# One transformer step: modulated norms, two attention mixes, gated merge, feed-forward

A Trainium2 kernel in Tile, and a series of changes to it. Each change is traced through the code, then its result is given.

The kernel runs one layer for two streams of 128 tokens, with every large weight matrix but `w_ada` cut into half-tile steps collected in `wsteps`. For each pair of steps `prep` loads weights into a `raw` tile, and for each step it splits half of them into a high and a low part in two `gen` tiles, up to `LA = 4` steps ahead; `mm3`, or the same three lines in `start_tile` and `split_unit`, adds three matmuls per product into PSUM. Attention, gates, the query and key norms and most modulation loads and transposes hang on step numbers through `at`, `pre_at` and `ex`, and `run` emits them between the weight steps; `norm2` and `norm2_T` run inside `split_unit`. Tile derives the semaphores from tile accesses, and a tile's slot is reused once its last reader is done. Activations stay in SBUF through the up and down projections, and only the final residual `x1` goes out as the two `y` outputs.

## The inputs

The reference program's inputs, by name, type and shape:

~~~text
x_prompt: float32 [1, 128, 2048]
x_sample: float32 [1, 128, 2048]
cache_a_k: float32 [1, 1, 128, 2, 128]
cache_a_v: float32 [1, 1, 128, 2, 128]
cache_b_k: float32 [1, 1, 128, 8, 128]
cache_b_v: float32 [1, 1, 128, 8, 128]
c: float32 [1, 2048]
c_ctx: float32 [2048]
norm1_w: float32 [1, 2048]
norm2_w: float32 [1, 2048]
w_ada: float32 [1, 2048, 12288]
b_ada: float32 [1, 12288]
w_in: float32 [1, 2048, 8704]
q_norm_a: float32 [1, 128]
k_norm_a: float32 [1, 128]
q_norm_b: float32 [1, 128]
k_norm_b: float32 [1, 128]
sink_a: float32 [1, 8]
rpb_b: float32 [1, 8, 15, 31]
w_br_a: float32 [1, 1024, 2048]
w_br_b: float32 [1, 1024, 2048]
w_out: float32 [1, 2048, 2048]
w_up: float32 [1, 2048, 8192]
w_down: float32 [1, 8192, 2048]
~~~

## The kernel

This version passes the check below.

~~~python
from contextlib import ExitStack
import numpy as np
import concourse.bass as bass
import concourse.tile as tile
from concourse import mybir
from concourse._compat import with_exitstack
from concourse.masks import make_identity
F32 = mybir.dt.float32
F32R = mybir.dt.float32r
AF = mybir.ActivationFunctionType
OP = mybir.AluOpType
AX = mybir.AxisListType
P = 128
D = 2048
KC = D // P
HD = 128
NH = 8
GRID_W = 64
NA_COLS = 16
DFF = 8192
EPS = 1e-6
NEG = -1e30
SCALE = HD ** -0.5
RAW = 5
GEN = 37
LA = 4
G1_AT, G1_GAP, G1_KIND = 110, 2, "P"
SS_AT, SS_GAP = 72, 3.7
G2_KIND = "V"
START_AT = (1, 2, 3, 4)
COL = {"qA": 0, "kvA": 1024, "qB": 1536, "kB": 2560, "vB": 3584, "gA": 4608, "gB": 6656}
@with_exitstack
def tile_hybrid_step(ctx: ExitStack, tc: tile.TileContext, a):
    nc = tc.nc
    ctx.enter_context(tc.manual_schedule())
    cp = ctx.enter_context(tc.tile_pool(name="consts", bufs=1))
    rawp = ctx.enter_context(tc.tile_pool(name="raw", bufs=RAW))
    gp = ctx.enter_context(tc.tile_pool(name="gen", bufs=GEN))
    sp = ctx.enter_context(tc.tile_pool(name="small", bufs=6))
    pacc = ctx.enter_context(tc.tile_pool(name="pacc", bufs=4, space=bass.MemoryType.PSUM))
    paux = ctx.enter_context(tc.tile_pool(name="paux", bufs=4, space=bass.MemoryType.PSUM))
    act, dve, pe, pool, sync = nc.scalar, nc.vector, nc.tensor, nc.gpsimd, nc.sync
    def G(name, dt=F32):
        return gp.tile([P, 1024], dt, name=name, tag="g")
    def SM(n, name):
        return sp.tile([P, 32], F32, name=name, tag="s", bufs=24)[:, :n]
    def bank(name, pool_=None):
        return (pool_ or paux).tile([P, 512], F32, name=name, tag="b")
    def copy(out, in_):
        act.activation(out, in_, AF.Copy)
    def split(hi, lo, full):
        copy(hi, full)
        dve.tensor_tensor(lo, full, hi.bitcast(F32), op=OP.subtract)
    ident = cp.tile([P, P], F32, name="ident")
    make_identity(nc, ident)
    xin = [a["x_prompt"][0], a["x_sample"][0]]
    xs = [[G(f"x{s}{h}") for h in range(2)] for s in range(2)]
    def load_xs(s):
        for h in range(2):
            sync.dma_start(xs[s][h], xin[s][:, 1024 * h:1024 * h + 1024])
    load_xs(0)
    rows1 = cp.tile([P, P], F32, name="rows1")
    rows2 = cp.tile([32, P], F32, name="rows2")
    sync.dma_start(rows1[0:16, :], a["c_ctx"].rearrange("(k p) -> k p", p=P))
    sync.dma_start(rows1[16:32, :], a["c"][0].rearrange("(k p) -> k p", p=P))
    sync.dma_start(rows1[32:128, :], a["b_ada"][0].rearrange("(k p) -> k p", p=P))
    sync.dma_start(rows2[0:16, :], a["norm1_w"][0].rearrange("(k p) -> k p", p=P))
    sync.dma_start(rows2[16:32, :], a["norm2_w"][0].rearrange("(k p) -> k p", p=P))
    load_xs(1)
    pw = cp.tile([P, 64], F32, name="pw")
    pool.memset(pw, -0.5)
    def rsqrt(out, in_, add):
        n = in_.shape[-1]
        t = SM(n, "rs")
        pool.tensor_scalar(t, in_, add, None, op0=OP.add)
        pool.tensor_tensor(out, t, pw[:, :n], op=OP.pow)
    sel = cp.tile([P, 2], F32, name="sel")
    dve.tensor_reduce(sel, ident.rearrange("p (j m) -> p m j", m=32)[:, 0:2, :], axis=AX.X, op=OP.add)
    sel2 = cp.tile([P, 2, P], F32R, name="sel2")
    for s in range(2):
        dve.tensor_copy(sel2[:, s, :], sel[:, s:s + 1].to_broadcast([P, P]))
    ones = cp.tile([P, P], F32R, name="ones")
    dve.tensor_scalar(ones, ident, 0.0, 1.0, op0=OP.mult, op1=OP.add)
    rx = []
    def stats(s):
        ss, ms, r = SM(2, "ss"), SM(1, "ms"), SM(1, "r")
        act.activation(G("junk"), xs[s][0], AF.Square, accum_out=ss[:, 0:1])
        sq = G("junk")
        dve.tensor_tensor(sq, xs[s][1], xs[s][1], op=OP.mult)
        dve.tensor_reduce(ss[:, 1:2], sq, axis=AX.X, op=OP.add)
        dve.tensor_scalar(ms, ss[:, 0:1], ss[:, 1:2], 1.0 / D, op0=OP.add, op1=OP.mult)
        rsqrt(r, ms, EPS)
        rx.append(r)
    stats(0)
    ps = bank("ps_rows")
    pe.transpose(ps[:, 0:128], rows1, ident)
    pe.transpose(ps[:, 128:160], rows2, ident[0:32, 0:32])
    colT = cp.tile([P, 160], F32, name="colT")
    dve.tensor_copy(colT, ps[:, 0:160])
    baT = colT[:, 32:128].rearrange("p (a k) -> p a k", k=KC)
    nwT = colT[:, 128:160].rearrange("p (a k) -> p a k", k=KC)
    sg = SM(32, "sg")
    act.activation(sg, colT[:, 0:32], AF.Sigmoid)
    cpad = cp.tile([P, KC, 32], F32, name="cpad")
    dve.memset(cpad, 0.0)
    dve.tensor_tensor(cpad[:, :, 0:2].rearrange("p k s -> p s k"),
                      colT[:, 0:32].rearrange("p (s k) -> p s k", s=2),
                      sg.rearrange("p (s k) -> p s k", s=2), op=OP.mult)
    stats(1)
    def raw_tile(src, name):
        t = rawp.tile([P, 4, 512], F32, name=name, tag="raw")
        sync.dma_start(t, src)
        return t
    def wsrc(w, k0, c0):
        return w[k0 * P:(k0 + 4) * P, c0:c0 + 512].rearrange("(k p) n -> p k n", p=P)
    wsteps = []
    cal = {}
    def at(i, fn):
        cal.setdefault(i, []).append(fn)
    pre = {}
    def add_w(src, mm, key, parts=None):
        box = {}
        for half in range(2):
            wsteps.append({"src": src, "half": half, "mm": mm, "box": box, "key": key, "i": len(wsteps), "parts": parts})
    def prep(st):
        box, half = st["box"], st["half"]
        if half == 0:
            box["raw"] = rawp.tile([P, 2048], F32, name="wraw", tag="raw")
            nk = 2 if st["parts"] else 4
            sync.dma_start(box["raw"].rearrange("p (k n) -> p k n", k=nk), st["src"])
        hi, lo = (t.rearrange("p (k n) -> p k n", k=2) for t in (G("wH", F32R), G("wL", F32R)))
        if st["parts"]:
            full = box["raw"].rearrange("p (k h n) -> p k h n", k=2, h=2)[:, :, half, :]
        else:
            full = box["raw"].rearrange("p (k n) -> p k n", k=4)[:, 2 * half:2 * half + 2, :]
        split(hi, lo, full)
        st["hl"] = (hi, lo)
    prep_next = [0]
    def prep_to(end):
        while prep_next[0] < min(len(wsteps), end):
            prep(wsteps[prep_next[0]])
            prep_next[0] += 1
    def run(la):
        for st in wsteps:
            for j in sorted(j for j in pre if j <= st["i"]):
                for fn in pre.pop(j):
                    fn()
            prep_to(st["i"] + la + 1)
            st["mm"](st)
            st["hl"] = None
            for fn in cal.pop(st["i"], []):
                fn()
    def mm3(acc, stat, st, first, last, order=(0, 1)):
        wh, wl = st["hl"]
        for k in range(2):
            kk = 2 * st["half"] + k
            for tb in order:
                sh, sl = stat(kk, tb)
                f, l = first and k == 0, last and k == 1
                pe.matmul(acc[tb], sh, wh[:, k, :], start=f, stop=False)
                pe.matmul(acc[tb], sh, wl[:, k, :], start=False, stop=False)
                pe.matmul(acc[tb], sl, wh[:, k, :], start=False, stop=l)
    w_ada = a["w_ada"][0]
    def ada_load(box, part, c0, kq, pair):
        t = rawp.tile([P, 2048], F32, name="araw", tag="raw")
        k0 = 4 * kq * P
        if pair:
            w = w_ada[k0:k0 + 4 * P, part * D:(part + 2) * D].rearrange("(k p) (w n) -> p k w n", p=P, w=2)
            for w2 in range(2):
                sync.dma_start(t.rearrange("p (k w n) -> p k w n", k=4, w=2)[:, :, w2, :], w[:, :, w2, c0:c0 + 256])
        else:
            sync.dma_start(t.rearrange("p (k n) -> p k n", k=4), wsrc(w_ada, 4 * kq, part * D + c0))
        box[kq] = t.rearrange("p (k n) -> p k n", k=4)
    def ada_mm(box, kq):
        raw = box.pop(kq)
        if kq == 0:
            box["ps"] = bank("ps_ada")
        for j in range(4):
            pe.matmul(box["ps"][32 * j:32 * j + 32, :], cpad[:, 4 * kq + j, :], raw[:, j, :],
                      start=kq == 0, stop=kq == 3, tile_position=(0, 32 * j))
    def ada_evac(box):
        box["S"] = sp.tile([P, 512], F32, name="S", tag="S", bufs=2)
        copy(box["S"], box.pop("ps"))
    mod = {}
    def ada_cols(box, nsub, c):
        if nsub not in mod:
            mod[nsub] = (cp.tile([P, KC, 2], F32, name=f"shT{nsub}"), cp.tile([P, KC, 2], F32, name=f"scT{nsub}"))
        shT, scT = mod[nsub]
        ps = bank("ps_sel")
        for i in range(4):
            pe.matmul(ps[:, 2 * i:2 * i + 2], box["S"][:, i * P:(i + 1) * P], sel, start=True, stop=True)
        k2 = slice(2 * c, 2 * c + 2)
        pv = ps[:, 0:8].rearrange("p (w k s) -> p w k s", w=2, s=2)
        for w, dst in ((1, scT), (0, shT)):
            b = baT[:, 3 * nsub + w, k2].unsqueeze(2).to_broadcast([P, 2, 2])
            dve.tensor_tensor(dst[:, k2, :], pv[:, w], b, op=OP.add)
        dve.scalar_tensor_tensor(scT[:, k2, :], scT[:, k2, :], 1.0,
                                 nwT[:, nsub, k2].unsqueeze(2).to_broadcast([P, 2, 2]), op0=OP.add, op1=OP.mult)
    hH, hL = [None] * 4, [None] * 4
    def make_h(c):
        shT, scT = mod[0]
        g = c // 2
        if c % 2 == 0:
            hH[g], hL[g] = (G(f"h{x}{g}", F32R).rearrange("p (k s t) -> p k s t", k=4, s=2) for x in "HL")
        for k in range(2):
            for s in range(2):
                kk, kg = 2 * c + k, 2 * (c % 2) + k
                v = xnT[g][:, kg, s, :]
                if s:
                    dve.tensor_scalar(v, v, scT[:, kk, s:s + 1], shT[:, kk, s:s + 1], op0=OP.mult, op1=OP.add)
                else:
                    act.activation(v, v, AF.Identity, scale=scT[:, kk, s:s + 1], bias=shT[:, kk, s:s + 1])
        k2 = slice(2 * (c % 2), 2 * (c % 2) + 2)
        split(hH[g][:, k2], hL[g][:, k2], xnT[g][:, k2])
    def h_stat(g):
        return lambda kk, tb: (hH[g][:, kk, tb, :], hL[g][:, kk, tb, :])
    xnT = [G(f"xnT{g}").rearrange("p (k s t) -> p k s t", k=4, s=2) for g in range(4)]
    def x_T(s, gs):
        for g in gs:
            xg = xs[s][g // 2][:, 512 * (g % 2):512 * (g % 2) + 512]
            if g % 2:
                act.activation(xg, xg, AF.Copy, scale=rx[s])
            else:
                dve.tensor_scalar(xg, xg, rx[s], None, op0=OP.mult)
            ps = bank("ps_xn")
            for k in range(4):
                pe.transpose(ps[:, k * P:(k + 1) * P], xg[:, k * P:(k + 1) * P], ident)
            psv = ps.rearrange("p (k t) -> p k t", k=4)
            if g % 2:
                copy(xnT[g][:, :, s, :], psv)
            else:
                dve.tensor_copy(xnT[g][:, :, s, :], psv)
    w_in = a["w_in"][0]
    first_units = [("qA", 0), ("qA", 1), ("kvA", 0), ("qB", 0), ("qB", 1), ("kB", 0), ("kB", 1), ("vB", 0)]
    late_units = [("vB", 1)]
    units = {}
    def start_tile(n, c):
        def mm(st):
            u = first_units[2 * n + st["half"]]
            acc = [bank("acc", pacc) for _ in range(2)]
            wh, wl = st["hl"]
            g = c // 2
            for k in range(2):
                kg = 2 * (c % 2) + k
                for tb in range(2):
                    sh, sl = hH[g][:, kg, tb, :], hL[g][:, kg, tb, :]
                    pe.matmul(acc[tb], sh, wh[:, k, :], start=k == 0, stop=False)
                    pe.matmul(acc[tb], sh, wl[:, k, :], start=False, stop=False)
                    pe.matmul(acc[tb], sl, wh[:, k, :], start=False, stop=k == 1)
            if c == 0:
                units[u] = G(f"u_{u[0]}{u[1]}").rearrange("p (s n) -> p s n", s=2)
            for tb in range(2):
                if c == 0:
                    copy(units[u][:, tb, :], acc[tb])
                else:
                    dve.tensor_tensor(units[u][:, tb, :], units[u][:, tb, :], acc[tb], op=OP.add)
        add_w(w_in[2 * c * P:(2 * c + 2) * P, 1024 * n:1024 * n + 1024].rearrange("(k p) n -> p k n", p=P), mm,
              (first_units[2 * n], first_units[2 * n + 1]), parts=True)
    def pre_at(i, fn):
        pre.setdefault(i, []).append(fn)
    def chain(box, c):
        ada_evac(box)
        ada_cols(box, 0, c)
        make_h(c)
    first = []
    for c in range(8):
        box = {}
        for kq in range(4):
            i = 8 * (c - 1) + START_AT[kq]
            if c:
                pre_at(max(i - 2, 1), lambda box=box, c=c, kq=kq: ada_load(box, 0, 256 * c, kq, True))
                at(i, lambda box=box, kq=kq: ada_mm(box, kq))
            else:
                first.append(lambda box=box, kq=kq: ada_mm(box, kq))
                ada_load(box, 0, 0, kq, True)
        if c:
            at(8 * (c - 1) + START_AT[3], lambda box=box, c=c: ada_evac(box))
            at(8 * (c - 1) + START_AT[3] + 1, lambda box=box, c=c: (ada_cols(box, 0, c), make_h(c)))
        else:
            first.insert(0, lambda: x_T(0, range(4)))
            first.insert(2, lambda: x_T(1, [0]))
            for g in range(1, 4):
                at(g, lambda g=g: x_T(1, [g]))
            first.append(lambda box=box, c=c: chain(box, c))
            for f in first[:-1]:
                pre_at(0, f)
            pre_at(0, first[-1])
    for c in range(8):
        for n in range(4):
            start_tile(n, c)
    def unit(w, c0, ktiles, stat, evac, key, order="both"):
        box = {}
        n = len(ktiles)
        for j, k0 in enumerate(ktiles):
            def mm(st, j=j):
                if j == 0 and st["half"] == 0:
                    box["acc"] = [bank("acc", pacc) for _ in range(2)]
                mm3(box["acc"], stat(j), st, j == 0 and st["half"] == 0, j == n - 1 and st["half"] == 1)
                if j == n - 1 and st["half"] == 1:
                    evac(box["acc"])
            add_w(wsrc(w, k0, c0), mm, key)
    def unit_raw(u):
        def evac(acc):
            units[u] = G(f"u_{u[0]}{u[1]}").rearrange("p (s n) -> p s n", s=2)
            for tb in range(2):
                copy(units[u][:, tb, :], acc[tb])
        return evac
    for u in late_units:
        unit(w_in, COL[u[0]] + 512 * u[1], [0, 4, 8, 12], h_stat, unit_raw(u), u)
    gates = {}
    sig_from = [10 ** 9]
    def unit_gate(u):
        def evac(acc):
            gates[u] = G(f"g_{u[0]}{u[1]}").rearrange("p (s n) -> p s n", s=2)
            for tb in range(2):
                act.activation(gates[u][:, tb, :], acc[tb], AF.Sigmoid if u in direct else AF.Copy)
        return evac
    direct = {("gA", 1), ("gA", 2), ("gA", 3)}
    for u in [("gB", n) for n in range(4)] + [("gA", n) for n in range(4)]:
        unit(w_in, COL[u[0]] + 512 * u[1], [0, 4, 8, 12], h_stat, unit_gate(u), u)
    def end_of(key):
        last = [st["i"] for st in wsteps if st["key"] == key]
        if not last:
            last = [st["i"] for st in wsteps if isinstance(st["key"][0], tuple) and st["key"][st["half"]] == key]
        return max(last)
    K2 = {}
    def load_consts():
        K2["rc"] = cp.tile([P, 2, 4, 32], F32, name="rope")
        sync.dma_start(K2["rc"].rearrange("p a b c -> p (a b c)"), a["rope"])
        wb = cp.tile([P, 4, HD], F32, name="wb")
        for n, name in enumerate(("q_norm_a", "k_norm_a", "q_norm_b", "k_norm_b")):
            sync.dma_start(wb[:, n, :], a[name][0].partition_broadcast(P))
        dve.tensor_scalar(wb, wb, float(HD) ** 0.5, None, op0=OP.mult)
        K2["wb"] = {"qA": wb[:, 0, :], "kvA": wb[:, 1, :], "qB": wb[:, 2, :], "kB": wb[:, 3, :]}
        sk = cp.tile([P, 2, NH], F32, name="sink")
        sync.dma_start(sk[:, 0, :], a["sink_a"][0].partition_broadcast(P))
        dve.tensor_scalar(sk[:, 1, :], sk[:, 0, :], -1.0, None, op0=OP.mult)
        K2["sink"], K2["nsink"] = sk[:, 0, :], sk[:, 1, :]
        ca = G("cacheA").rearrange("p (a h d) -> p a h d", a=4, h=2)
        sync.dma_start(ca[:, 0], a["cache_a_k"][0, 0])
        sync.dma_start(ca[:, 1], a["cache_a_v"][0, 0])
        cbk, cbv = (G(n).rearrange("p (h d) -> p h d", h=NH) for n in ("cbk", "cbv"))
        sync.dma_start(cbk, a["cache_b_k"][0, 0])
        sync.dma_start(cbv, a["cache_b_v"][0, 0])
        K2["ca"], K2["cbk"], K2["cbv"] = ca, cbk, cbv
    def load_bias():
        rev = G("rev").rearrange("p (h r c) -> p h r c", h=NH, r=2)
        rpb = a["rpb_b"]
        nr, ncol = rpb.shape[2], rpb.shape[3]
        for r in range(2):
            for r2 in range(2):
                off = rpb.offset + (r2 - r + nr // 2) * ncol + ncol // 2 - (GRID_W - 1)
                src = bass.AP(tensor=rpb.tensor, offset=off, ap=[[1, GRID_W], [nr * ncol, NH], [1, GRID_W]])
                sync.dma_start(rev[r * GRID_W:(r + 1) * GRID_W, :, r2, :], src)
        J = cp.tile([P, P], F32, name="J")
        pool.memset(J, 0.0)
        for r in range(2):
            pool.affine_select(J, J, [[1, P]], OP.not_equal, 1.0, base=1 - GRID_W - 2 * GRID_W * r, channel_multiplier=1)
        K2["rev"], K2["J"] = rev.rearrange("p h r c -> p (h r c)"), J
    def turn_bias():
        bias = G("bias").rearrange("p (h r c) -> p h r c", h=NH, r=2)
        for i in range(2):
            ps = bank("ps_bias")
            pe.matmul(ps, K2["J"], K2["rev"][:, i * 512:(i + 1) * 512], start=True, stop=True)
            copy(bias[:, 4 * i:4 * i + 4].rearrange("p h r c -> p (h r c)"), ps)
        del K2["rev"]
        for r in range(2):
            q = slice(r * GRID_W, (r + 1) * GRID_W)
            for r2 in range(2):
                n = GRID_W - NA_COLS
                v = bias[q, :, r2, 0:n]
                pool.affine_select(v, v, [[0, NH], [1, n]], OP.is_ge, NEG, base=NA_COLS // 2, channel_multiplier=-1)
                v = bias[q, :, r2, NA_COLS:]
                pool.affine_select(v, v, [[0, NH], [-1, n]], OP.is_ge, NEG, base=NA_COLS // 2 - 1 - NA_COLS,
                                   channel_multiplier=1)
        K2["bias"] = bias.rearrange("p h r c -> p h (r c)")
    def cache_T():
        ca, cbk = K2["ca"], K2["cbk"]
        ps = bank("ps_cT")
        for h in range(2):
            pe.transpose(ps[:, h * P:(h + 1) * P], ca[:, 0, h, :], ident)
        copy(ca[:, 2:4].rearrange("p a h d -> p (a h d)")[:, 0:256], ps[:, 0:256])
        K2["kTcA"] = ca[:, 2]
        t = G("kTcB").rearrange("p (h d) -> p h d", h=NH)
        for g in range(2):
            ps = bank("ps_cT")
            for h in range(4):
                pe.transpose(ps[:, h * P:(h + 1) * P], cbk[:, 4 * g + h, :], ident)
            copy(t[:, 4 * g:4 * g + 4, :].rearrange("p h d -> p (h d)"), ps)
        K2["kTcB"] = t
    at(44, load_consts)
    at(46, load_bias)
    at(56, turn_bias)
    at(54, cache_T)
    T = {}
    def qk_post(u, nh):
        name = u[0]
        raw = units[u]
        x4 = raw.rearrange("p s (h d) -> p s h d", d=HD)[:, :, 0:nh, :]
        sq = G("sq").rearrange("p (s h d) -> p s h d", s=2, d=HD)[:, :, 0:nh, :]
        for s in range(2):
            act.activation(sq[:, s].rearrange("p h d -> p (h d)"), raw[:, s, 0:nh * HD], AF.Square)
        ssq, r = SM(2 * nh, "ssq"), SM(2 * nh, "rq")
        dve.tensor_reduce(ssq.rearrange("p (s h) -> p s h", s=2), sq, axis=AX.X, op=OP.add)
        rsqrt(r, ssq, HD * EPS)
        w = K2["wb"][name]
        for s in range(2):
            for h in range(nh):
                dve.scalar_tensor_tensor(x4[:, s, h, :], x4[:, s, h, :], r[:, s * nh + h:s * nh + h + 1], w,
                                         op0=OP.mult, op1=OP.mult)
        if name in ("qA", "kvA"):
            rc = K2["rc"]
            y = x4[:, 1].rearrange("p h (b c) -> p h b c", c=32)
            t2 = sq[:, 0].rearrange("p h (b c) -> p h b c", c=32)
            for h in range(nh):
                dve.tensor_tensor(t2[:, h, 0::2, :], y[:, h, 1::2, :], rc[:, 1, 0::2, :], op=OP.mult)
                dve.tensor_tensor(t2[:, h, 1::2, :], y[:, h, 0::2, :], rc[:, 1, 1::2, :], op=OP.mult)
            cosb = rc[:, 0].rearrange("p b c -> p (b c)").unsqueeze(1).to_broadcast([P, nh, HD])
            dve.tensor_tensor(x4[:, 1], x4[:, 1], cosb, op=OP.mult)
            dve.tensor_tensor(x4[:, 1], x4[:, 1], sq[:, 0], op=OP.add)
        if name == "kvA":
            pool.dma_start(a["new_a_k"][0, 0].rearrange("t h d -> t (h d)"), raw[:, 0, 0:256])
            pool.dma_start(a["new_a_v"][0, 0].rearrange("t h d -> t (h d)"), raw[:, 0, 256:512])
        if name == "kB":
            pool.dma_start(a["new_b_k"][0, 0, :, 4 * u[1]:4 * u[1] + 4, :].rearrange("t h d -> t (h d)"), raw[:, 0, :])
    def qk_T(u, nh):
        x4 = units[u].rearrange("p s (h d) -> p s h d", d=HD)
        t = G(f"T_{u[0]}{u[1]}").rearrange("p (s h d) -> p s h d", s=2, d=HD)
        for s in range(2):
            ps = bank("ps_qT")
            for h in range(nh):
                pe.transpose(ps[:, h * P:(h + 1) * P], x4[:, s, h, :], ident)
            copy(t[:, s, 0:nh, :].rearrange("p h d -> p (h d)"), ps[:, 0:nh * P])
        T[u] = t
    def v_out(u):
        pool.dma_start(a["new_b_v"][0, 0, :, 4 * u[1]:4 * u[1] + 4, :].rearrange("t h d -> t (h d)"), units[u][:, 0, :])
    e0 = end_of(("vB", 0))
    post_at = {("kvA", 0): e0 - 4, ("qA", 0): e0 - 2, ("qA", 1): e0 + 1, ("kB", 0): e0 + 4, ("qB", 0): e0 + 7,
               ("kB", 1): e0 + 10, ("qB", 1): e0 + 13}
    for u, nh in ((("kvA", 0), 2), (("qA", 0), 4), (("qA", 1), 4), (("kB", 0), 4), (("qB", 0), 4), (("kB", 1), 4), (("qB", 1), 4)):
        e = post_at[u]
        at(e, lambda u=u, nh=nh: qk_post(u, nh))
        at(e + 5, lambda u=u, nh=nh: qk_T(u, nh))
    for n in range(2):
        at(end_of(("vB", n)), lambda n=n: v_out(("vB", n)))
    oH, oL = {}, {}
    def att_job(mix, s, g):
        st = {}
        nb = 1 + s
        nk = P * nb
        def kT(h, b):
            if mix == "A":
                return T["kvA", 0][:, s, g, :] if b == 0 else K2["kTcA"][:, g, :]
            return T["kB", g][:, s, h, :] if b == 0 else K2["kTcB"][:, 4 * g + h, :]
        def v(h, b):
            if mix == "A":
                return units["kvA", 0][:, s, 256 + g * P:256 + (g + 1) * P] if b == 0 else K2["ca"][:, 1, g, :]
            return units["vB", g][:, s, h * P:(h + 1) * P] if b == 0 else K2["cbv"][:, 4 * g + h, :]
        def scores():
            q = T["q" + mix, g]
            st["S"] = []
            for i in range(nb):
                st["S"].append(bank("ps_S"))
            hb = 4 // nb
            for h in range(4):
                for b in range(nb):
                    o = ((h % hb) * nb + b) * P
                    pe.matmul(st["S"][h // hb][:, o:o + P], q[:, s, h, :], kT(h, b), start=True, stop=True)
            prob = st["P"] = G("prob").rearrange("p (h k) -> p h k", h=4)
            mx, nm, den = SM(4, "mx"), SM(4, "nm"), SM(4, "den")
            sv = [x.rearrange("p (h k) -> p h k", h=hb) for x in st["S"]]
            if mix == "B" and s == 1:
                for i in range(nb):
                    hs = slice(i * hb, (i + 1) * hb)
                    dve.scalar_tensor_tensor(prob[:, hs, 0:P], sv[i][:, :, 0:P], SCALE,
                                             K2["bias"][:, 4 * g + i * hb:4 * g + (i + 1) * hb, :], op0=OP.mult, op1=OP.add)
                    act.activation(prob[:, hs, P:2 * P], sv[i][:, :, P:2 * P], AF.Copy, scale=SCALE)
                dve.tensor_reduce(mx, prob[:, :, 0:nk], axis=AX.X, op=OP.max)
                dve.tensor_scalar(nm, mx, -1.0, None, op0=OP.mult)
                for h in range(4):
                    act.activation(prob[:, h, 0:nk], prob[:, h, 0:nk], AF.Exp, bias=nm[:, h:h + 1], accum_out=den[:, h:h + 1])
            else:
                for i in range(nb):
                    dve.tensor_reduce(mx[:, i * hb:(i + 1) * hb], sv[i], axis=AX.X, op=OP.max)
                if mix == "A":
                    dve.scalar_tensor_tensor(nm, mx, -SCALE, K2["nsink"][:, 4 * g:4 * g + 4], op0=OP.mult, op1=OP.min)
                else:
                    dve.tensor_scalar(nm, mx, -SCALE, None, op0=OP.mult)
                for h in range(4):
                    act.activation(prob[:, h, 0:nk], sv[h // hb][:, h % hb, :], AF.Exp, bias=nm[:, h:h + 1], scale=SCALE,
                                   accum_out=den[:, h:h + 1])
            if mix == "A":
                es = SM(4, "es")
                dve.tensor_tensor(es, nm, K2["sink"][:, 4 * g:4 * g + 4], op=OP.add)
                act.activation(es, es, AF.Exp)
                dve.tensor_tensor(den, den, es, op=OP.add)
            rd = SM(4, "rd")
            dve.reciprocal(rd, den)
            for h in range(4):
                dve.tensor_scalar(prob[:, h, 0:nk], prob[:, h, 0:nk], rd[:, h:h + 1], None, op0=OP.mult)
        def probs_T():
            st["PT"] = G("probT").rearrange("p (b h q) -> p b h q", b=2, h=4)
            for b in range(nb):
                ps = bank("ps_PT")
                for h in range(4):
                    pe.transpose(ps[:, h * P:(h + 1) * P], st["P"][:, h, b * P:(b + 1) * P], ident)
                copy(st["PT"][:, b].rearrange("p h q -> p (h q)"), ps)
        def values():
            ps = bank("ps_o")
            if mix == "A":
                for b in range(nb):
                    pe.matmul(ps, v(0, b), st["PT"][:, b].rearrange("p h q -> p (h q)"), start=b == 0, stop=b == nb - 1)
            else:
                for h in range(4):
                    for b in range(nb):
                        pe.matmul(ps[:, h * P:(h + 1) * P], v(h, b), st["PT"][:, b, h, :], start=b == 0, stop=b == nb - 1)
            if (mix, g) not in oH:
                oH[mix, g], oL[mix, g] = (G(f"o{x}{mix}{g}", F32R).rearrange("p (h s q) -> p h s q", h=4, s=2) for x in "HL")
            psv = ps.rearrange("p (h q) -> p h q", h=4)
            copy(oH[mix, g][:, :, s, :], psv)
            dve.tensor_tensor(oL[mix, g][:, :, s, :], psv, oH[mix, g][:, :, s, :].bitcast(F32), op=OP.subtract)
        return scores, probs_T, values
    t0 = post_at["qA", 0] + 7
    jobs = [("A", 0, 0), ("A", 1, 0), ("A", 0, 1), ("A", 1, 1), ("B", 0, 0), ("B", 1, 0), ("B", 0, 1), ("B", 1, 1)]
    for n, (mix, s, g) in enumerate(jobs):
        if mix == "A":
            t = max(t0 + 5 * n, post_at["qA", g] + 7)
        else:
            t = max(t0 + 5 * n, end_of(("vB", g)) + 2, post_at["qB", g] + 7)
        f = att_job(mix, s, g)
        at(t, f[0])
        at(t + 4, f[1])
        at(t + 6, f[2])
        att_end = t + 6
    def sigmoids():
        for u in gates:
            if u not in direct:
                t = gates[u].rearrange("p s n -> p (s n)")
                act.activation(t, t, AF.Sigmoid)
    sig_at = end_of(("gA", 0)) + 2
    assert att_end < sig_at
    at(sig_at, sigmoids)
    mH, mL = [None] * 4, [None] * 4
    mt = {}
    def tT(src, hi, lo):
        for s in range(2):
            ps = bank("ps_T")
            for k in range(4):
                pe.transpose(ps[:, k * P:(k + 1) * P], src[:, s, k * P:(k + 1) * P], ident)
            psv = ps.rearrange("p (k t) -> p k t", k=4)
            copy(hi[:, :, s, :], psv)
            dve.tensor_tensor(lo[:, :, s, :], psv, hi[:, :, s, :].bitcast(F32), op=OP.subtract)
    def HL(name):
        return [G(name + x, F32R).rearrange("p (k s t) -> p k s t", k=4, s=2) for x in "HL"]
    def br_unit(n):
        def evac_a(acc):
            for s in range(2):
                dve.tensor_tensor(gates["gA", n][:, s, :], gates["gA", n][:, s, :], acc[s], op=OP.mult)
        def evac_b(acc):
            gb = gates.pop(("gB", n))
            ga = gates.pop(("gA", n))
            for s in range(2):
                dve.tensor_tensor(gb[:, s, :], gb[:, s, :], acc[s], op=OP.mult)
                dve.tensor_tensor(ga[:, s, :], ga[:, s, :], gb[:, s, :], op=OP.add)
            mt[n] = ga
        def stat(mix):
            return lambda j: (lambda kk, tb: (oH[mix, j][:, kk, tb, :], oL[mix, j][:, kk, tb, :]))
        unit(a["w_br_a"][0], 512 * n, [0, 4], stat("A"), evac_a, ("ya", n))
        unit(a["w_br_b"][0], 512 * n, [0, 4], stat("B"), evac_b, ("yb", n))
        def trans():
            mH[n], mL[n] = HL(f"m{n}")
            tT(mt.pop(n), mH[n], mL[n])
        at(end_of(("yb", n)) + 2, trans)
    br0 = len(wsteps)
    for n in range(4):
        br_unit(n)
    x1 = {}
    gbc = {}
    def load_x(n):
        x1[n] = G(f"x1_{n}").rearrange("p (s n) -> p s n", s=2)
        for s in range(2):
            sync.dma_start(x1[n][:, s, :], xin[s][:, n * 512:(n + 1) * 512])
    ssq2 = cp.tile([P, 2, 4], F32, name="ssq2")
    def resid(which, acc, n, s):
        t = sp.tile([P, 512], F32, name="t", tag="S", bufs=2)
        dve.tensor_tensor(t, gbc[which, n][:, s, :], acc, op=OP.mult)
        dve.tensor_tensor(x1[n][:, s, :], x1[n][:, s, :], t, op=OP.add)
    def square_sum(n, s):
        t = sp.tile([P, 512], F32, name="t", tag="S", bufs=2)
        act.activation(t, x1[n][:, s, :], AF.Square, accum_out=ssq2[:, s, n:n + 1])
    def m_stat(j):
        return lambda kk, tb: (mH[j][:, kk, tb, :], mL[j][:, kk, tb, :])
    for n in range(4):
        at(br0 + 8 * n, lambda n=n: load_x(n))
    h2 = {}
    def out_unit(n):
        def evac(acc):
            for s in range(2):
                resid("g1", acc[s], n, s)
                square_sum(n, s)
        unit(a["w_out"][0], 512 * n, [0, 4, 8, 12], m_stat, evac, ("out", n))
    def split_unit(w, c0, stat, evac_s, key, mid):
        box = {"hl": []}
        tiles = [{} for _ in range(4)]
        def pass_s(s, at_k):
            for j in range(8):
                st = box["hl"][j]
                for k in range(2):
                    kk = 2 * (j % 2) + k
                    sh, sl = stat(j // 2)(kk, s)
                    pe.matmul(box["acc"][s], sh, st[0][:, k, :], start=j == 0 and k == 0, stop=False)
                    pe.matmul(box["acc"][s], sh, st[1][:, k, :], start=False, stop=False)
                    pe.matmul(box["acc"][s], sl, st[0][:, k, :], start=False, stop=j == 7 and k == 1)
                for fn in at_k.get(j, []):
                    fn()
            evac_s(box["acc"][s], s)
        for j in range(4):
            def mm(st, j=j):
                jj = 2 * j + st["half"]
                if jj == 0:
                    box["acc"] = [bank("acc", pacc) for _ in range(2)]
                box["hl"].append(st["hl"])
                stt = st["hl"]
                for k in range(2):
                    kk = 2 * st["half"] + k
                    sh, sl = stat(j)(kk, 0)
                    pe.matmul(box["acc"][0], sh, stt[0][:, k, :], start=jj == 0 and k == 0, stop=False)
                    pe.matmul(box["acc"][0], sh, stt[1][:, k, :], start=False, stop=False)
                    pe.matmul(box["acc"][0], sl, stt[0][:, k, :], start=False, stop=jj == 7 and k == 1)
                for fn in mid.get((0, jj), []):
                    fn()
                if jj == 7:
                    evac_s(box["acc"][0], 0)
                    pass_s(1, {i: mid.get((1, i), []) for i in range(8)})
                    box.clear()
            add_w(wsrc(w, 4 * j, c0), mm, key)
    for n in range(3):
        out_unit(n)
    h2f, h2H, h2L = {}, {}, {}
    def norm2(s):
        sst, ms, r = SM(1, "ss"), SM(1, "ms"), SM(1, "r")
        dve.tensor_reduce(sst, ssq2[:, s, :], axis=AX.X, op=OP.add)
        dve.tensor_scalar(ms, sst, 1.0 / D, None, op0=OP.mult)
        rsqrt(r, ms, EPS)
        for n in range(4):
            if n not in h2f:
                h2f[n] = G(f"h2f{n}").rearrange("p (s n) -> p s n", s=2)
            dve.tensor_scalar(h2f[n][:, s, :], x1[n][:, s, :], r, None, op0=OP.mult)
    def norm2_T(s):
        shT, scT = mod[1]
        for g in range(4):
            if g not in h2H:
                h2H[g], h2L[g] = HL(f"h2{g}")
            ps = bank("ps_h2")
            for k in range(4):
                pe.transpose(ps[:, k * P:(k + 1) * P], h2f[g][:, s, k * P:(k + 1) * P], ident)
            full = h2f[g][:, s, :].rearrange("p (k t) -> p k t", k=4)
            for k in range(4):
                kk = 4 * g + k
                if k % 2:
                    act.activation(full[:, k, :], ps[:, k * P:(k + 1) * P], AF.Identity,
                                   scale=scT[:, kk, s:s + 1], bias=shT[:, kk, s:s + 1])
                else:
                    dve.tensor_scalar(full[:, k, :], ps[:, k * P:(k + 1) * P], scT[:, kk, s:s + 1], shT[:, kk, s:s + 1],
                                      op0=OP.mult, op1=OP.add)
            split(h2H[g][:, :, s, :], h2L[g][:, :, s, :], full)
    def evac_out3(acc, s):
        resid("g1", acc, 3, s)
        square_sum(3, s)
        norm2(s)
    split_unit(a["w_out"][0], 512 * 3, m_stat, evac_out3, ("out", 3), {(1, 3): [lambda: norm2_T(0)]})
    aH, aL = {}, {}
    up_r = {}
    def h2_stat(j):
        return lambda kk, tb: (h2H[j][:, kk, tb, :], h2L[j][:, kk, tb, :])
    def up_evac(n, acc, s):
        if n not in up_r:
            up_r[n] = G(f"up{n}").rearrange("p (s n) -> p s n", s=2)
        act.activation(up_r[n][:, s, :], acc, AF.Relu)
        act.activation(up_r[n][:, s, :], up_r[n][:, s, :], AF.Square)
    def up_T(n):
        aH[n], aL[n] = HL(f"a{n}")
        tT(up_r.pop(n), aH[n], aL[n])
    def up_unit(n):
        w, c0 = a["w_up"][0], 512 * n
        if n == 0:
            split_unit(w, c0, h2_stat, lambda acc, s: up_evac(0, acc, s), ("up", 0), {(0, 3): [lambda: norm2_T(1)]})
        else:
            unit(w, c0, [0, 4, 8, 12], h2_stat,
                 lambda acc: [up_evac(n, acc[s], s) for s in range(2)], ("up", n))
        at(end_of(("up", n)) + 2, lambda: up_T(n))
    def down_unit(p, n):
        def evac(acc):
            for s in range(2):
                resid("g2", acc[s], n, s)
                if p == 3:
                    out = a["y_prompt"] if s == 0 else a["y_sample"]
                    sync.dma_start(out[0][:, n * 512:(n + 1) * 512], x1[n][:, s, :])
        def stat(j):
            return lambda kk, tb: (aH[4 * p + j][:, kk, tb, :], aL[4 * p + j][:, kk, tb, :])
        unit(a["w_down"][0], 512 * n, [16 * p + 4 * j for j in range(4)], stat, evac, ("down", p, n))
    up_unit(0)
    for n in range(1, 4):
        up_unit(n)
    for p in range(4):
        if p < 3:
            up_unit(4 * p + 4)
        for n in range(4):
            down_unit(p, n)
        if p < 3:
            for n in range(4 * p + 5, 4 * p + 8):
                up_unit(n)
    def ex(i, fn):
        extra.setdefault(i, []).append(fn)
    extra = {}
    def spread(h, n):
        hi, lo = G("SH", F32R)[:, 0:512 * n], G("SL", F32R)[:, 0:512 * n]
        split(hi, lo, h)
        return hi, lo
    def gate_pe(box, part, n):
        t = G("gS")
        pool.memset(t[:, 512:], 0.0)
        pool.dma_start(t[0:2, 512:], a["b_ada"][0, part * D + n * 512:part * D + (n + 1) * 512].partition_broadcast(2))
        dve.tensor_tensor(t[:, 0:512], box.pop("ps"), t[:, 512:], op=OP.add)
        box["hl"] = spread(t[:, 0:512], 1)
    def gate_bc(which, n, box, kind):
        gbc[which, n] = G(f"{which}_{n}").rearrange("p (s n) -> p s n", s=2)
        for s in range(2):
            ps = bank("ps_g")
            for i, t in enumerate(box["hl"]):
                if kind == "P":
                    pe.matmul(ps, sel2[:, s, :], t, start=i == 0, stop=i == 1)
                else:
                    pe.matmul(ps, ones, t[:, 512 * s:512 * s + 512], start=i == 0, stop=i == 1)
            copy(gbc[which, n][:, s, :], ps)
    def gate_init(box, part, n):
        box["acc"] = G("gacc").rearrange("p (s n) -> p s n", s=2)
        pool.memset(box["acc"], 0.0)
        for s in range(2):
            pool.dma_start(box["acc"][0:1, s, :], a["b_ada"][:, part * D + n * 512:part * D + (n + 1) * 512])
    def gate_dve(box, kq, half):
        for j in (2 * half, 2 * half + 1):
            for s in range(2):
                dve.scalar_tensor_tensor(box["acc"][:, s, :], box[kq][:, j, :], cpad[:, 4 * kq + j, s:s + 1],
                                         box["acc"][:, s, :], op0=OP.mult, op1=OP.add)
    def sched_gate(which, part, i0, gap, kind):
        for n in range(4):
            box = {}
            if kind == "V":
                ex(i0 + 4 * n * gap - 2, lambda box=box, n=n: gate_init(box, part, n))
            for kq in range(4):
                i = i0 + (4 * n + kq) * gap
                pre_at(i - 3, lambda box=box, n=n, kq=kq: ada_load(box, part, 512 * n, kq, False))
                if kind == "P":
                    ex(i, lambda box=box, kq=kq: ada_mm(box, kq))
                else:
                    ex(i, lambda box=box, kq=kq: gate_dve(box, kq, 0))
                    ex(i + 1, lambda box=box, kq=kq: (gate_dve(box, kq, 1), box.pop(kq)))
            if kind == "P":
                ex(i, lambda box=box, n=n: gate_pe(box, part, n))
            else:
                ex(i + 2, lambda box=box: box.update(hl=spread(box.pop("acc").rearrange("p s n -> p (s n)"), 2)))
            ex(i + 3, lambda n=n, box=box: gate_bc(which, n, box, kind))
        return i + 3
    end = sched_gate("g1", 2, G1_AT, G1_GAP, G1_KIND)
    assert end <= br0 + 32, (end, br0)
    for c in range(8):
        box = {}
        for kq in range(4):
            i = SS_AT + int((4 * c + kq) * SS_GAP)
            pre_at(i - 3, lambda box=box, c=c, kq=kq: ada_load(box, 3, 256 * c, kq, True))
            ex(i, lambda box=box, kq=kq: ada_mm(box, kq))
        ex(i, lambda box=box: ada_evac(box))
        ex(i + 1, lambda box=box, c=c: ada_cols(box, 1, c))
    assert i + 1 <= end_of(("out", 2)), (i, end_of(("out", 2)))
    end = sched_gate("g2", 5, end_of(("up", 0)) + 1, 2, G2_KIND)
    assert end <= end_of(("down", 0, 0))
    for i, fns in extra.items():
        cal[i] = fns + cal.get(i, [])
    run(LA)
    assert not cal and not pre, (sorted(cal), sorted(pre))
_INS = ["x_prompt", "x_sample", "cache_a_k", "cache_a_v", "cache_b_k", "cache_b_v", "c", "c_ctx", "norm1_w", "norm2_w",
        "w_ada", "b_ada", "w_in", "q_norm_a", "k_norm_a", "q_norm_b", "k_norm_b", "sink_a", "rpb_b", "w_br_a", "w_br_b",
        "w_out", "w_up", "w_down"]
_OUTS = [("y_prompt", (1, 128, 2048)), ("y_sample", (1, 128, 2048)), ("new_a_k", (1, 1, 128, 2, 128)),
         ("new_a_v", (1, 1, 128, 2, 128)), ("new_b_k", (1, 1, 128, 8, 128)), ("new_b_v", (1, 1, 128, 8, 128))]
def _rope_table():
    n = HD // 4
    pos = np.arange(128)
    inv = np.float32(10000.0) ** (-np.arange(n, dtype=np.float32) / np.float32(n))
    out = np.zeros((128, 2, 4, n), np.float32)
    for i, p in enumerate((pos // GRID_W, pos % GRID_W)):
        ang = p.astype(np.float32)[:, None] * inv
        out[:, 0, 2 * i] = out[:, 0, 2 * i + 1] = np.cos(ang)
        out[:, 1, 2 * i], out[:, 1, 2 * i + 1] = -np.sin(ang), np.sin(ang)
    return out.reshape(128, 2 * HD)
def kernel(**inputs):
    import concourse.bacc as bacc
    from concourse.bass_utils import run_bass_kernel_spmd
    nc = bacc.Bacc("TRN2", target_bir_lowering=False, num_devices=1)
    arrays, aps = {}, {}
    given = {n: np.ascontiguousarray(inputs[n]) for n in _INS}
    given["rope"] = _rope_table()
    for n, v in given.items():
        arrays[f"in_{n}"] = v
        aps[n] = nc.dram_tensor(f"in_{n}", v.shape, mybir.dt.from_np(v.dtype), kind="ExternalInput").ap()
    for n, shape in _OUTS:
        aps[n] = nc.dram_tensor(f"out_{n}", shape, F32, kind="ExternalOutput").ap()
    with tile.TileContext(nc) as tc:
        tile_hybrid_step(tc, aps)
    r = run_bass_kernel_spmd(nc, [arrays], core_ids=[0])
    return tuple(r.results[0][f"out_{n}"] for n, _ in _OUTS)
~~~

## The check

Each version is built for the chip and then run in the instruction-level simulator with its race detector on. The run must end, and the outputs must be finite and agree with the reference within bounds. A version can fail by a data race (a PSUM bank conflict among them), a semaphore race, a deadlock, NaN or inf, wrong values, a read of memory that it has not written, or a refusal by the build. The simulator fills memory that was never written with NaN and refuses most reads of bytes that still belong to an earlier tile. Tile gives a tile its slot at its first write; tiles of one tag take their slots in the order in which the code first writes them, while other ready work may be reordered; a deadlock over slots is found when the kernel is built.

## Change 1, to the kernel above

~~~diff
--- before.py
+++ after.py
@@ -26,7 +26,8 @@
 LA = 4
 G1_AT, G1_GAP, G1_KIND = 110, 2, "P"
 SS_AT, SS_GAP = 72, 3.7
-G2_KIND = "V"
+PIECES = [[2 * i, 2 * i + 1] for i in range(8)]
+G2_KIND, G2_GAP = "V", 6
 START_AT = (1, 2, 3, 4)
 COL = {"qA": 0, "kvA": 1024, "qB": 1536, "kB": 2560, "vB": 3584, "gA": 4608, "gB": 6656}
 @with_exitstack
@@ -689,11 +690,20 @@
             unit(w, c0, [0, 4, 8, 12], h2_stat,
                  lambda acc: [up_evac(n, acc[s], s) for s in range(2)], ("up", n))
         at(end_of(("up", n)) + 2, lambda: up_T(n))
+    dsum = {}
     def down_unit(p, n):
         def evac(acc):
+            if p == 0:
+                dsum[n] = G(f"dsum{n}").rearrange("p (s n) -> p s n", s=2)
             for s in range(2):
-                resid("g2", acc[s], n, s)
+                d = dsum[n][:, s, :]
+                if p == 0:
+                    copy(d, acc[s])
+                else:
+                    dve.tensor_tensor(d, d, acc[s], op=OP.add)
                 if p == 3:
+                    dve.tensor_tensor(d, d, gbc["g2", n][:, s, :], op=OP.mult)
+                    dve.tensor_tensor(x1[n][:, s, :], x1[n][:, s, :], d, op=OP.add)
                     out = a["y_prompt"] if s == 0 else a["y_sample"]
                     sync.dma_start(out[0][:, n * 512:(n + 1) * 512], x1[n][:, s, :])
         def stat(j):
@@ -773,8 +783,8 @@
         ex(i, lambda box=box: ada_evac(box))
         ex(i + 1, lambda box=box, c=c: ada_cols(box, 1, c))
     assert i + 1 <= end_of(("out", 2)), (i, end_of(("out", 2)))
-    end = sched_gate("g2", 5, end_of(("up", 0)) + 1, 2, G2_KIND)
-    assert end <= end_of(("down", 0, 0))
+    end = sched_gate("g2", 5, end_of(("up", 2)), G2_GAP, G2_KIND)
+    assert end <= end_of(("down", 2, 3))
     for i, fns in extra.items():
         cal[i] = fns + cal.get(i, [])
     run(LA)
~~~

The down projection now accumulates each column block in a `dsum[n]` tile across passes and applies `gbc["g2", n]` and the residual once in the last pass, with the g2 gate built later at a gap of 6. Two things are to be checked: whether the 37 `gen` slots suffice while `dsum` stays live across passes, and whether each `gbc["g2", n]` is written before the `p == 3` evacuation reads it.

`up_unit(8)` takes steps 296 to 303 and `down_unit(1, n)` steps 304 to 335. `sched_gate` starts at step 223 with gap 6, so the fourth gate's `spread` stands at step 315 and its `gate_bc` at 316. Live there are ten `aH`/`aL` tiles (4 to 7 for this pass, 8 from `up_T(8)` at step 305), eight `h2H`/`h2L`, four `x1`, four `dsum`, three `g2` and `gacc`: 30. `SH` makes 31. `LA = 4` has prepared weights through step 319; once 315 and 316 are consumed, 317 to 319 still hold six `wH`/`wL`. That is 37 of 37.

`SL` is the 38th. `gacc` is freed only after the subtraction that writes `SL`, and `SH` only after `gate_bc`. Under `tc.manual_schedule()` the `gate_bc` matmuls reading `SL` stand before those of steps 317 to 319, so these six weight tiles, and behind them the `a` and `h2` tiles, wait for `SL`. The circle is closed.

`gate_bc` stands at steps 244, 268, 292 and 316, the `p == 3` evacuations at 431 to 455. That order is right, but the fourth `gate_bc` can never run.

Verdict: it deadlocks.

Result: the version deadlocked.

~~~text
DeadlockException: Deadlock detected!
Tile SL_8163 (needed by I-8165, InstTensorTensor from kernel.py::54) is waiting for a slot of tag 'g' of pool 'gen' (bufs=37); all of that tag's slots are held by SH_8162, a4H_6597, a4L_6598, a5H_7420, a5L_7421, a6H_7593, a6L_7594, a7H_7783, a7L_7784, a8H_7954, a8L_7955, dsum0_6738, dsum1_6897, dsum2_7050, dsum3_7218, g2_0_6675, g2_1_7155, g2_2_7671, gacc_7696, h20H_5605, h20L_5606, h21H_5618, h21L_5619, h22H_5631, h22L_5632, h23H_5644, h23L_5645, wH_8104, wH_8126, wH_8146, wL_8105, wL_8127, wL_8147, x1_0_4221, x1_1_4421, x1_2_4601, x1_3_4795.
Tile wraw_8349 (needed by I-8350, InstDMACopy from kernel.py::131) is waiting for a slot of tag 'raw' of pool 'raw' (bufs=5); all of that tag's slots are held by wraw_8166, wraw_8209, wraw_8245, wraw_8281, wraw_8315.
[cut]
~~~

## Change 2, to the kernel above

This one passes the check and is taken as given; some later changes start from it.

~~~diff
--- before.py
+++ after.py
@@ -21,12 +21,13 @@
 EPS = 1e-6
 NEG = -1e30
 SCALE = HD ** -0.5
-RAW = 5
-GEN = 37
+RAW = 4
+GEN = 40
 LA = 4
 G1_AT, G1_GAP, G1_KIND = 110, 2, "P"
 SS_AT, SS_GAP = 72, 3.7
-G2_KIND = "V"
+PIECES = [[2 * i, 2 * i + 1] for i in range(8)]
+G2_KIND, G2_GAP = "V", 6
 START_AT = (1, 2, 3, 4)
 COL = {"qA": 0, "kvA": 1024, "qB": 1536, "kB": 2560, "vB": 3584, "gA": 4608, "gB": 6656}
 @with_exitstack
@@ -43,7 +44,7 @@
     def G(name, dt=F32):
         return gp.tile([P, 1024], dt, name=name, tag="g")
     def SM(n, name):
-        return sp.tile([P, 32], F32, name=name, tag="s", bufs=24)[:, :n]
+        return sp.tile([P, 32], F32, name=name, tag="s", bufs=14)[:, :n]
     def bank(name, pool_=None):
         return (pool_ or paux).tile([P, 512], F32, name=name, tag="b")
     def copy(out, in_):
@@ -689,27 +690,35 @@
             unit(w, c0, [0, 4, 8, 12], h2_stat,
                  lambda acc: [up_evac(n, acc[s], s) for s in range(2)], ("up", n))
         at(end_of(("up", n)) + 2, lambda: up_T(n))
+    dsum = {}
     def down_unit(p, n):
         def evac(acc):
+            if p == 0:
+                dsum[n] = G(f"dsum{n}").rearrange("p (s n) -> p s n", s=2)
             for s in range(2):
-                resid("g2", acc[s], n, s)
-                if p == 3:
+                d = dsum[n][:, s, :]
+                if p == 0:
+                    copy(d, acc[s])
+                else:
+                    dve.tensor_tensor(d, d, acc[s], op=OP.add)
+                if p == len(PIECES) - 1:
+                    dve.tensor_tensor(d, d, gbc["g2", n][:, s, :], op=OP.mult)
+                    dve.tensor_tensor(x1[n][:, s, :], x1[n][:, s, :], d, op=OP.add)
                     out = a["y_prompt"] if s == 0 else a["y_sample"]
                     sync.dma_start(out[0][:, n * 512:(n + 1) * 512], x1[n][:, s, :])
         def stat(j):
-            return lambda kk, tb: (aH[4 * p + j][:, kk, tb, :], aL[4 * p + j][:, kk, tb, :])
-        unit(a["w_down"][0], 512 * n, [16 * p + 4 * j for j in range(4)], stat, evac, ("down", p, n))
-    up_unit(0)
-    for n in range(1, 4):
+            return lambda kk, tb: (aH[PIECES[p][j]][:, kk, tb, :], aL[PIECES[p][j]][:, kk, tb, :])
+        unit(a["w_down"][0], 512 * n, [4 * j for j in PIECES[p]], stat, evac, ("down", p, n))
+    for n in PIECES[0]:
         up_unit(n)
-    for p in range(4):
-        if p < 3:
-            up_unit(4 * p + 4)
+    for p in range(len(PIECES)):
+        nxt = PIECES[p + 1] if p + 1 < len(PIECES) else []
+        for n in nxt[:1]:
+            up_unit(n)
         for n in range(4):
             down_unit(p, n)
-        if p < 3:
-            for n in range(4 * p + 5, 4 * p + 8):
-                up_unit(n)
+        for n in nxt[1:]:
+            up_unit(n)
     def ex(i, fn):
         extra.setdefault(i, []).append(fn)
     extra = {}
@@ -773,8 +782,8 @@
         ex(i, lambda box=box: ada_evac(box))
         ex(i + 1, lambda box=box, c=c: ada_cols(box, 1, c))
     assert i + 1 <= end_of(("out", 2)), (i, end_of(("out", 2)))
-    end = sched_gate("g2", 5, end_of(("up", 0)) + 1, 2, G2_KIND)
-    assert end <= end_of(("down", 0, 0))
+    end = sched_gate("g2", 5, end_of(("up", 2)), G2_GAP, G2_KIND)
+    assert end <= end_of(("down", len(PIECES) - 2, 3))
     for i, fns in extra.items():
         cal[i] = fns + cal.get(i, [])
     run(LA)
~~~

## Change 3, to the kernel above

~~~diff
--- before.py
+++ after.py
@@ -26,7 +26,7 @@
 LA = 4
 G1_AT, G1_GAP, G1_KIND = 110, 2, "P"
 SS_AT, SS_GAP = 72, 3.7
-G2_KIND = "V"
+G2_KIND, G2_GAP = "V", 6
 START_AT = (1, 2, 3, 4)
 COL = {"qA": 0, "kvA": 1024, "qB": 1536, "kB": 2560, "vB": 3584, "gA": 4608, "gB": 6656}
 @with_exitstack
@@ -43,7 +43,7 @@
     def G(name, dt=F32):
         return gp.tile([P, 1024], dt, name=name, tag="g")
     def SM(n, name):
-        return sp.tile([P, 32], F32, name=name, tag="s", bufs=24)[:, :n]
+        return sp.tile([P, 32], F32, name=name, tag="s", bufs=14)[:, :n]
     def bank(name, pool_=None):
         return (pool_ or paux).tile([P, 512], F32, name=name, tag="b")
     def copy(out, in_):
@@ -689,11 +689,20 @@
             unit(w, c0, [0, 4, 8, 12], h2_stat,
                  lambda acc: [up_evac(n, acc[s], s) for s in range(2)], ("up", n))
         at(end_of(("up", n)) + 2, lambda: up_T(n))
+    dsum = {}
     def down_unit(p, n):
         def evac(acc):
+            if p == 0:
+                dsum[n] = G(f"dsum{n}").rearrange("p (s n) -> p s n", s=2)
             for s in range(2):
-                resid("g2", acc[s], n, s)
+                d = dsum[n][:, s, :]
+                if p == 0:
+                    copy(d, acc[s])
+                else:
+                    dve.tensor_tensor(d, d, acc[s], op=OP.add)
                 if p == 3:
+                    dve.tensor_tensor(d, d, gbc["g2", n][:, s, :], op=OP.mult)
+                    dve.tensor_tensor(x1[n][:, s, :], x1[n][:, s, :], d, op=OP.add)
                     out = a["y_prompt"] if s == 0 else a["y_sample"]
                     sync.dma_start(out[0][:, n * 512:(n + 1) * 512], x1[n][:, s, :])
         def stat(j):
@@ -773,8 +782,8 @@
         ex(i, lambda box=box: ada_evac(box))
         ex(i + 1, lambda box=box, c=c: ada_cols(box, 1, c))
     assert i + 1 <= end_of(("out", 2)), (i, end_of(("out", 2)))
-    end = sched_gate("g2", 5, end_of(("up", 0)) + 1, 2, G2_KIND)
-    assert end <= end_of(("down", 0, 0))
+    end = sched_gate("g2", 5, end_of(("up", 2)), G2_GAP, G2_KIND)
+    assert end <= end_of(("down", 2, 3))
     for i, fns in extra.items():
         cal[i] = fns + cal.get(i, [])
     run(LA)
~~~

The down projection sums its passes in `dsum[n]` and applies the g2 gate once at the end, the gate is scheduled later at a gap of 6, and the small-tile tag drops from 24 buffers to 14. Two things are to be checked: whether 14 `s` slots cover the `SM` tiles live together, and whether 37 `g` slots cover `dsum` beside `x1`, `h2H`/`h2L`, `aH`/`aL`, `gbc` and the weight splits.

`SM` tiles are short-lived: `scores` writes at most five (`mx`, `nm`, `den`, `es`, `rd`), `qk_post` three with `rsqrt`, `norm2` four, and none outlives its call. Only the two `rx` tiles do, until `x_T` ends at step 3, and both `stats` calls with `sg` write nine in all. Fourteen `s` slots cover that.

For tag `g`, take step 315, where the fourth g2 gate calls `spread` (start 223, gap 6). Pass 1 of the down projection occupies steps 304 to 335, and `up_T(8)` ran at 305. Held are `aH`/`aL` 4 to 8 (10), `h2H`/`h2L` (8), `x1` (4), `dsum` (4), `g2` (3) and `gacc` (1): 30. The weights of steps 317 to 319, prepared under `LA = 4`, add six, and `SH` is the 37th.

`SL` finds no slot. Its subtraction is the last reader of `gacc`. `gate_bc` at step 316 is the last reader of `SH` and also reads `SL`. The Trainium skill, "TensorE: Matmul & The Clock Gate", has matmuls start in program order, and `tc.manual_schedule()` keeps the code's, so steps 317 to 319 queue behind `gate_bc`. Their six tiles, and the later readers of everything else, wait for `SL`: a deadlock.

Verdict: it deadlocks.

Result: the version deadlocked.

~~~text
DeadlockException: Deadlock detected!
Tile SL_8163 (needed by I-8165, InstTensorTensor from kernel.py::53) is waiting for a slot of tag 'g' of pool 'gen' (bufs=37); all of that tag's slots are held by SH_8162, a4H_6597, a4L_6598, a5H_7420, a5L_7421, a6H_7593, a6L_7594, a7H_7783, a7L_7784, a8H_7954, a8L_7955, dsum0_6738, dsum1_6897, dsum2_7050, dsum3_7218, g2_0_6675, g2_1_7155, g2_2_7671, gacc_7696, h20H_5605, h20L_5606, h21H_5618, h21L_5619, h22H_5631, h22L_5632, h23H_5644, h23L_5645, wH_8104, wH_8126, wH_8146, wL_8105, wL_8127, wL_8147, x1_0_4221, x1_1_4421, x1_2_4601, x1_3_4795.
Tile wraw_8349 (needed by I-8350, InstDMACopy from kernel.py::130) is waiting for a slot of tag 'raw' of pool 'raw' (bufs=5); all of that tag's slots are held by wraw_8166, wraw_8209, wraw_8245, wraw_8281, wraw_8315.
[cut]
~~~

## Change 4, on top of change 2

~~~diff
--- before.py
+++ after.py
@@ -21,8 +21,8 @@
 EPS = 1e-6
 NEG = -1e30
 SCALE = HD ** -0.5
-RAW = 4
-GEN = 40
+RAW = 5
+GEN = 37
 LA = 4
 G1_AT, G1_GAP, G1_KIND = 110, 2, "P"
 SS_AT, SS_GAP = 72, 3.7
~~~

The raw weight pool grows from four buffers to five and the general pool `gen` shrinks from 40 to 37, with the eight-piece down projection left as it is. Two things are to be checked: whether 37 `g` slots let every tile's first write proceed during the passes that hold `dsum`, `gbc`, `x1` and `aH`/`aL`, and whether they also suffice in the earlier attention and gate phases.

Outside `split_unit`, `LA = 4` leaves at most five `wH`/`wL` pairs open while `prep` writes, ten tiles. A piece's pass adds eight `h2H`/`h2L`, four `x1`, four `dsum` and three `aH`/`aL` pairs: its own two and the one `up_T` writes at its second step. That is 32. Four finished `g2` tiles make 36, as do two `g2` with `SH` and `SL` at step 292, or three with `gacc` from step 294. The fourth `spread`, at step 315, falls between passes: only `a6` and `a7` are held, and the sum is 34.

Attention is fullest at step 89: eight `hH`/`hL`, four `T`, three `units`, four cache and bias tiles, four `oH`/`oL`, two gates, `prob`, `probT` and ten weight tiles, 37. Step 133 of the gates needs 37, with `SH` and `SL`. At step 199 `split_unit` keeps eight pairs beside four prepared ones; with eight `mH`/`mL`, four `x1` and `g1_3` that is 37, and `norm2(0)` wants four `h2f`. The `pass_s(1)` matmuls for `j` 0 to 3 precede every transpose of `h2f` and free twelve tiles, so 25 + 4 `h2f` + 8 `h2H`/`h2L` is 37. At step 207 twelve pairs again, eight `h2H`/`h2L`, four `x1` and `up0` make 37. Every first write finds a slot.

Verdict: it passes the check.

Result: the version passed the check.

## Change 5, on top of change 2

~~~diff
--- before.py
+++ after.py
@@ -701,7 +701,7 @@
                     copy(d, acc[s])
                 else:
                     dve.tensor_tensor(d, d, acc[s], op=OP.add)
-                if p == len(PIECES) - 1:
+                if p == 3:
                     dve.tensor_tensor(d, d, gbc["g2", n][:, s, :], op=OP.mult)
                     dve.tensor_tensor(x1[n][:, s, :], x1[n][:, s, :], d, op=OP.add)
                     out = a["y_prompt"] if s == 0 else a["y_sample"]
~~~

The condition in `down_unit`'s `evac` that guards the gate multiply, the residual add and the output store changes from `p == len(PIECES) - 1` to `p == 3`. Two things are to be checked: whether `gbc["g2", n]` is fully written before that evacuation reads it, and whether `dsum[n]` holds the contribution of every entry of `PIECES` when it is multiplied and `x1[n]` is stored.

`down_unit(3, n)` occupies steps 320 to 335, so its evacuations follow steps 323, 327, 331 and 335. `sched_gate` starts at step 223 with gap 6, which places `gate_bc` for the four column blocks at steps 244, 268, 292 and 316. Each `gbc["g2", n]` is written earlier in code order than its read, and Tile's tracking of the tile orders the two. That place holds.

`PIECES` has eight entries of two up tiles, and each entry covers 1024 of the 8192 rows of `w_down`. `dsum[n]` is copied at `p == 0` and added to at every later `p`. At `p == 3` it holds pieces 0 to 3, which are rows 0 to 4095. At that moment it is multiplied by the gate, added to `x1[n]` and stored by `sync.dma_start`.

For `p` 4 to 7 the add still runs, now into an already gated `d`, but the guard is false, so nothing but that add reads `d` and nothing is stored again. `y_prompt` and `y_sample` therefore lack half of the feed-forward sum. The four cache outputs come from `units` much earlier and stay right. Nothing races or stalls; the two `y` outputs are simply wrong.

Verdict: it gives wrong values.

Result: the version gave wrong values.

~~~text
output 0 (1, 128, 2048): relative error 7.101e-01 (under 2e-2 is asked for); farthest at (0, 0, 1274): 1145.3829345703125 for -7946.3505859375
output 1 (1, 128, 2048): relative error 7.103e-01 (under 2e-2 is asked for); farthest at (0, 60, 1056): 3681.44091796875 for -3849.100830078125
output 2 (1, 1, 128, 2, 128): relative error 6.180e-07 (under 2e-2 is asked for); farthest at (0, 0, 5, 1, 64): 6.1049485206604 for 6.1049675941467285
output 3 (1, 1, 128, 2, 128): relative error 6.199e-07 (under 2e-2 is asked for); farthest at (0, 0, 63, 0, 37): 5.277359485626221 for 5.277382850646973
output 4 (1, 1, 128, 8, 128): relative error 6.116e-07 (under 2e-2 is asked for); farthest at (0, 0, 24, 6, 64): -5.87880802154541 for -5.8788251876831055
[cut]
~~~
